# A change to a kernel

A Trainium2 kernel in Tile. Each change is traced through the code before it is run; then its result is given, and at the end why.

## The inputs

From the reference program:

~~~python
D_MODEL = 2048
BATCH = 1
SEQ = 256
DEPTH = 1
A_HEADS = 8
A_HEAD_DIM = 128
A_WIDTH = A_HEADS * A_HEAD_DIM
MOBA_BLOCK = 256
MOBA_TOPK = 3
MOBA_QBLOCK = 64
R_HEADS = 4
R_QK_DIM = 256
R_V_DIM = 512
R_QK_WIDTH = R_HEADS * R_QK_DIM
R_V_WIDTH = R_HEADS * R_V_DIM
R_CHUNK = 256
_FF_RAW = -(-8 * D_MODEL // 3)
D_FF = -(-_FF_RAW // 256) * 256
EPS = 1e-6
SEQ_ALIGN = 256
kernel_name = "moba_retention_gated_hybrid"
_drawn_inputs = setup_inputs
def setup_inputs(seed: int = 0) -> dict:
    key = jax.random.key(seed)
    ks = jax.random.split(key, 12)
    _, in_cols = _split_points()
    f32 = jnp.float32
    def w(k, shape, fan_in):
        return jax.random.normal(k, shape, f32) * (fan_in ** -0.5)
    def gain(k, shape):
        return 1.0 + 0.02 * jax.random.normal(k, shape, f32)
    return {
        "x": jax.random.normal(ks[0], (BATCH, SEQ, D_MODEL), f32),
        "w_in": w(ks[1], (DEPTH, D_MODEL, in_cols), D_MODEL),
        "w_o_attn": w(ks[2], (DEPTH, A_WIDTH, D_MODEL), A_WIDTH),
        "w_o_ret": w(ks[3], (DEPTH, R_V_WIDTH, D_MODEL), R_V_WIDTH),
        "w_out": w(ks[4], (DEPTH, D_MODEL, D_MODEL), D_MODEL),
        "q_norm": gain(ks[5], (DEPTH, A_HEAD_DIM)),
        "k_norm": gain(ks[6], (DEPTH, A_HEAD_DIM)),
        "norm_mix": gain(ks[7], (DEPTH, D_MODEL)),
        "norm_ffn": gain(ks[8], (DEPTH, D_MODEL)),
        "w_ffn_in": w(ks[9], (DEPTH, D_MODEL, 2 * D_FF), D_MODEL),
        "w_ffn_out": w(ks[10], (DEPTH, D_FF, D_MODEL), D_FF),
    }
def setup_inputs(seed=0):
    import zlib
    import numpy as np
    out = dict(_drawn_inputs(seed))
    spreads = {}
    factors = {'q_norm': 8.0, 'k_norm': 8.0, 'norm_mix': 3.675, 'norm_ffn': 4.09}
    for name, (base, spread) in spreads.items():
        noise = np.random.default_rng([zlib.crc32(name.encode()), seed]).standard_normal(out[name].shape)
        drawn = base * np.exp(spread * noise) if base else spread * noise
        out[name] = __import__('jax').numpy.asarray(drawn.astype(out[name].dtype))
    for name, factor in factors.items():
        out[name] = (out[name] * factor).astype(out[name].dtype)
    return out
~~~

## The kernel

This version passes the check below.

~~~python
import math
from contextlib import ExitStack
import concourse.bass as bass
import concourse.tile as tile
from concourse import mybir
from concourse._compat import with_exitstack
from concourse.masks import make_identity
F32 = mybir.dt.float32
F32R = mybir.dt.float32r
AF = mybir.ActivationFunctionType
ALU = mybir.AluOpType
AX = mybir.AxisListType
PSUM = bass.MemoryType.PSUM
P = 128
S = 256
NB = S // P
D = 2048
NK = D // P
NC = 512
AH, AD = 8, 128
RH, RD, RV = 4, 256, 512
FF = 5632
NJ = FF // NC
NF = FF // P
EPS = 1e-6
FAR = 1e30
LOAD_KT = 4
PARTS = (3, 3, 3, 2)
PLAIN = (0, 2, 4, 6, 9)
FIRST = 4
WARM = 9
SPLIT_KT = 2
LOAD_AHEAD = 8
SPLIT_AHEAD = 3
MOVE = 9
@with_exitstack
def hybrid_layer_kernel(ctx, tc, xt, x, w_in, w_oa, w_or, w_out, qg, kg, gm, gf, w_fi, w_fo, out):
    nc = tc.nc
    const = ctx.enter_context(tc.tile_pool(name="const", bufs=1))
    big = ctx.enter_context(tc.tile_pool(name="big", bufs=1))
    wp = ctx.enter_context(tc.tile_pool(name="wp", bufs=1))
    ep = ctx.enter_context(tc.tile_pool(name="ep", bufs=1))
    sp = ctx.enter_context(tc.tile_pool(name="sp", bufs=1))
    dr = ctx.enter_context(tc.tile_pool(name="dr", bufs=1, space=bass.MemoryType.DRAM))
    att_scope = ExitStack()
    at = att_scope.enter_context(tc.tile_pool(name="at", bufs=1))
    ps = ctx.enter_context(tc.tile_pool(name="ps", bufs=1, space=PSUM))
    count = [0]
    def nm(s):
        count[0] += 1
        return f"{s}_{count[0]}"
    def unit(dt=F32R, shape=(P, 2048)):
        return big.tile(list(shape), dt, tag="u", bufs=14, name=nm("u"))
    def pair():
        return ep.tile([P, NB, NC], F32, tag="e", bufs=5, name=nm("e"))
    def small(w):
        return sp.tile([P, w], F32, tag="s", bufs=24, name=nm("s"))
    def bank():
        return ps.tile([P, NC], F32, tag="sd", bufs=4, name=nm("sd"))
    def split(hi, lo, src, scale=None):
        if scale is None:
            nc.scalar.activation(hi, src, AF.Copy)
            nc.vector.tensor_tensor(lo, src, hi, op=ALU.subtract)
        else:
            nc.scalar.activation(hi, src, AF.Copy, scale=scale)
            nc.vector.scalar_tensor_tensor(lo, src, scale, hi, op0=ALU.mult, op1=ALU.subtract)
    def mm3(o, lhs, rhs, start=True, stop=True):
        (lh, ll), (rh, rl) = lhs, rhs
        nc.tensor.matmul(o, lh, rh, start=start, stop=False)
        nc.tensor.matmul(o, lh, rl, start=False, stop=False)
        nc.tensor.matmul(o, ll, rh, start=False, stop=stop)
    def rsqrt(a, w):
        r = small(w)
        t = small(w)
        nc.scalar.activation(r, a, AF.Sqrt)
        nc.vector.reciprocal(r, r)
        nc.vector.tensor_tensor(t, r, r, op=ALU.mult)
        nc.vector.tensor_tensor(t, t, a, op=ALU.mult)
        nc.vector.tensor_scalar(t, t, -0.5, 1.5, op0=ALU.mult, op1=ALU.add)
        nc.vector.tensor_tensor(r, r, t, op=ALU.mult)
        return r
    groups = []
    raws = {}
    extra = []
    def raw_tile(key, small_=False):
        if small_:
            raws[key] = extra[0].tile([P, SPLIT_KT, NC], F32, tag="raw2", bufs=4, name=nm("raw"))
        else:
            raws[key] = wp.tile([P, LOAD_KT, NC], F32, tag="raw", bufs=3, name=nm("raw"))
        return raws[key]
    newest = {}
    def traced():
        return nc.cur_bb.bb.instructions[-1]
    def split_weights(hi, lo, src):
        nc.scalar.activation(hi, src, AF.Copy)
        newest["hi"] = traced()
        nc.vector.tensor_tensor(lo, src, hi, op=ALU.subtract)
        newest["lo"] = traced()
    def in_turn(fn, *a):
        with tc.issue_after(newest["hi"]), tc.issue_after(newest["lo"]):
            fn(*a)
    def wparts():
        return [wp.tile([P, SPLIT_KT, NC], F32R, tag=x, bufs=SPLIT_AHEAD + 1, name=nm("w" + x)) for x in ("hi", "lo")]
    def load_tiles(t, k0, step, w, kts, a, ln):
        n = len(kts)
        d = kts[1] - kts[0] if n > 1 else 1
        src = w[kts[0] * P:(kts[-1] + 1) * P, a:a + ln].rearrange("(k p) n -> p k n", p=P)[:, ::d, :]
        nc.sync.dma_start(t[:, k0:k0 + (n - 1) * step + 1:step, :], src)
    def plain(w, cols, kts, lhs, evac, before=None, load_kt=LOAD_KT, end=0.0):
        ci = nm("c")
        st = {}
        begin = not groups
        out_groups = []
        def load(i):
            if (ci, i) in raws:
                return
            t = raw_tile((ci, i), load_kt == SPLIT_KT)
            step = 1 if begin and i < FIRST else SPLIT_KT if begin else load_kt
            n_all = len(kts[i:i + load_kt])
            for k in range(0, n_all, step):
                kk = kts[i + k:i + min(k + step, n_all)]
                c0 = 0
                for a, ln in cols:
                    load_tiles(t[:, :, c0:c0 + ln], k, 1, w, kk, a, ln)
                    c0 += ln
                if begin:
                    load_xt(kk[0], len(kk))
        def split_(j, n):
            if begin:
                for k in range(n):
                    split_xt(j + k)
            hi, lo = st[j] = wparts()
            o = j % load_kt
            split_weights(hi[:, 0:n, :], lo[:, 0:n, :], raws[ci, j - o][:, o:o + n, :])
        def mm(j, n):
            if j == 0:
                if before:
                    before()
                st["acc"] = [ps.tile([P, NC], F32, tag="pm", bufs=4, name=nm("pm")) for _ in range(NB)]
            hi, lo = st.pop(j)
            for b in range(NB):
                bs = slice(b * P, (b + 1) * P)
                for i in range(n):
                    lh, ll = lhs(kts[j + i])
                    mm3(st["acc"][b], (lh[:, bs], ll[:, bs]), (hi[:, i, :], lo[:, i, :]),
                        start=j + i == 0, stop=j + i == len(kts) - 1)
            if j + n == len(kts):
                evac(st.pop("acc"))
        j = 0
        while j < len(kts):
            n = 1 if begin and j < FIRST else SPLIT_KT
            out_groups.append((lambda i=j - j % load_kt: load(i), lambda j=j, n=n: split_(j, n), lambda j=j, n=n: mm(j, n), 2, 2.72,
                               1.22 + (end if j + n == len(kts) else 0)))
            j += n
        return out_groups
    def strassen(w, ca, cb, evac):
        ci = nm("c")
        st = {}
        k1 = lambda kk: kk // 2 * 4 + kk % 2
        out_groups = []
        def sd():
            return ps.tile([P, NC], F32, tag="sd", bufs=4, name=nm("sd"))
        def pm():
            return ps.tile([P, NC], F32, tag="pm", bufs=4, name=nm("pm"))
        def first_load(i, n):
            if (ci, i, n) not in raws:
                k = k1(4 * i + 2 * n)
                load_tiles(raw_tile((ci, i, n), True), 0, 1, w, [k, k + 1], ca, NC)
        def first_split(i, n):
            hi, lo = st["f", i, n] = wparts()
            split_weights(hi, lo, raws[ci, i, n])
        def first_mm(i, n):
            if i == 0 and n == 0:
                st["P"] = pm()
            hi, lo = st.pop(("f", i, n))
            for k in range(2):
                kk = 4 * i + 2 * n + k
                mm3(st["P"], lhs_s("A11", kk), (hi[:, k, :], lo[:, k, :]), start=kk == 0, stop=kk == NK // 2 - 1)
            if i == 1 and n == 1:
                st["c"] = pair()
                nc.scalar.activation(st["c"][:, 0, :], st.pop("P"), AF.Copy)
        def load(kk):
            if (ci, "m", kk) in raws:
                return
            t = raw_tile((ci, "m", kk))
            k = k1(kk)
            load_tiles(t, 0, 3, w, [k, k + 2], ca, NC)
            load_tiles(t, 1, 1, w, [k, k + 2], cb, NC)
        def split_(kk, g):
            t = raws[ci, "m", kk]
            hi, lo = st[kk, g] = wparts()
            if g == 0:
                nc.vector.tensor_tensor(t[:, 0:2, :], t[:, 0:3:2, :], t[:, 1:2, :].to_broadcast([P, 2, NC]), op=ALU.add)
                split_weights(hi, lo, t[:, 2:4, :])
                nc.vector.tensor_tensor(t[:, 2, :], t[:, 0, :], t[:, 2, :], op=ALU.add)
                nc.vector.tensor_tensor(t[:, 3, :], t[:, 2, :], t[:, 3, :], op=ALU.add)
            elif g == 1:
                split_weights(hi, lo, t[:, 0:2, :])
            else:
                split_weights(hi, lo, t[:, 2:4, :])
        def mm(kk, g):
            if kk == 0 and g == 0:
                for x in "YTWZ":
                    st[x] = sd()
                for x in "XV":
                    st[x] = pm()
            hi, lo = st.pop((kk, g))
            todo = ((("S4", "T"), ("A12", "Y")), (("S1", "W"), ("S3", "V")), (("S2", "X"), ("A22", "Z")))[g]
            for i, (a, x) in enumerate(todo):
                mm3(st[x], lhs_s(a, kk), (hi[:, i, :], lo[:, i, :]), start=kk == 0, stop=kk == NK // 2 - 1)
            if kk == NK // 2 - 1 and g == 2:
                evac(st)
        for i in range(2):
            for n in range(2):
                out_groups.append((lambda i=i, n=n: first_load(i, n), lambda i=i, n=n: first_split(i, n), lambda i=i, n=n: first_mm(i, n), 1, 1.36, 1.22))
        for kk in range(NK // 2):
            for g in range(3):
                out_groups.append((lambda kk=kk: load(kk), lambda kk=kk, g=g: split_(kk, g), lambda kk=kk, g=g: mm(kk, g), 1, 1.36,
                                   3.82 if g == 0 else 8.2 if kk == NK // 2 - 1 and g == 2 else 1.22))
        return out_groups
    def mixed(a, b, lead, tail):
        r = b[:lead]
        b, end = b[lead:len(b) - tail], b[len(b) - tail:]
        share = sum(g[5] for g in a + b) / sum(g[4] for g in a + b)
        late = 0.0
        a, b = list(a), list(b)
        while a or b:
            g = (b if b and (late > 0 or not a) else a).pop(0)
            late += g[5] - share * g[4]
            r.append(g)
        return r + end
    jobs = []
    now = [0]
    def later(d, fn, *a):
        count[0] += 1
        jobs.append((now[0] + 2 * d, count[0], fn, a))
    def run_jobs(upto):
        while True:
            due = [j for j in jobs if j[0] <= upto]
            if not due:
                return
            j = min(due, key=lambda j: j[:2])
            jobs.remove(j)
            j[2](*j[3])
    g_mix = const.tile([P, NK], F32, name="g_mix")
    g_ffn = const.tile([P, NK], F32, name="g_ffn")
    nc.gpsimd.dma_start(g_mix, gm)
    zero = const.tile([P, NC], mybir.dt.bfloat16, name="zero")
    nc.vector.memset(zero, 0.0)
    warm = small(4)
    nc.scalar.activation(warm, zero[:, 0:4], AF.Copy)
    wb = bank()
    for _ in range(WARM):
        nc.tensor.matmul(wb, zero[:, 0:P], zero, start=True, stop=True)
    xtv = xt.rearrange("p (k s) -> p k s", s=S)
    hT = [(unit(shape=(P, 8, S)), unit(shape=(P, 8, S))) for _ in range(2)]
    xraw = {}
    def load_xt(kt, n):
        if kt % 4 == 0:
            xraw[kt // 4] = pair().rearrange("p b (k s) -> p (b k) s", s=S)
        nc.sync.dma_start(xraw[kt // 4][:, kt % 4:kt % 4 + n, :], xtv[:, kt:kt + n, :])
    def split_xt(kt):
        h, l = hT[kt // 8]
        split(h[:, kt % 8, :], l[:, kt % 8, :], xraw[kt // 4][:, kt % 4, :], scale=g_mix[:, kt:kt + 1])
    def lhs_h(kt):
        h, l = hT[kt // 8]
        return h[:, kt % 8, :], l[:, kt % 8, :]
    ident = at.tile([P, P], F32, name="ident")
    rel = at.tile([P, 3 * P], F32, name="rel")
    dec = at.tile([P, RH, S], F32, name="dec")
    gqk = const.tile([P, 2], F32, name="gqk")
    rstd = const.tile([P, NB], F32, name="rstd")
    rstd_q = const.tile([P, NB], F32, name="rstd_q")
    rstd_n = const.tile([P, NB], F32, name="rstd_n")
    rstd_c = const.tile([P, NB], F32, name="rstd_c")
    rstd2 = const.tile([P, NB], F32, name="rstd2")
    ss = const.tile([P, NB], F32, name="ss")
    ss2 = const.tile([P, NB, 4], F32, name="ss2")
    def build_consts():
        nc.gpsimd.dma_start(g_ffn, gf)
        nc.gpsimd.dma_start(gqk[:, 0:1], qg)
        nc.gpsimd.dma_start(gqk[:, 1:2], kg)
        make_identity(nc, ident)
        nc.gpsimd.iota(rel[:, 0:P], pattern=[[-1, P]], base=0, channel_multiplier=1, allow_small_or_imprecise_dtypes=True)
        nc.gpsimd.iota(rel[:, P:3 * P], pattern=[[-1, 2 * P]], base=P, channel_multiplier=1, allow_small_or_imprecise_dtypes=True)
        nc.gpsimd.affine_select(out=rel[:, 0:P], in_=rel[:, 0:P], compare_op=ALU.is_ge, fill=FAR, base=0,
                                pattern=[[-1, P]], channel_multiplier=1)
        nc.gpsimd.affine_select(out=rel[:, P:3 * P], in_=rel[:, P:3 * P], compare_op=ALU.is_ge, fill=FAR, base=P,
                                pattern=[[-1, 2 * P]], channel_multiplier=1)
        d = pair()[:, 0, 0:S]
        nc.gpsimd.iota(d, pattern=[[1, S]], base=0, channel_multiplier=-1, allow_small_or_imprecise_dtypes=True)
        for h in range(RH):
            nc.scalar.activation(dec[:, h, :], d, AF.Exp, scale=math.log(1.0 - 2.0 ** (-5.0 - h)))
            nc.gpsimd.affine_select(out=dec[:, h, :], in_=dec[:, h, :], compare_op=ALU.is_ge, fill=0.0, base=0,
                                    pattern=[[1, S]], channel_multiplier=-1)
    xrow = {}
    def load_x():
        for b in range(NB):
            xrow[b] = unit(F32)
            nc.sync.dma_start(xrow[b], x[b * P:(b + 1) * P, :])
    def stats():
        for b in range(NB):
            t = unit(F32)
            nc.scalar.activation(t, xrow[b], AF.Square, accum_out=ss[:, b:b + 1])
        a = small(NB)
        nc.vector.tensor_scalar(a, ss, 1.0 / D, EPS, op0=ALU.mult, op1=ALU.add)
        r = rsqrt(a, NB)
        nc.vector.tensor_copy(rstd, r)
        nc.vector.tensor_scalar(rstd_q, r, AD ** -0.5, None, op0=ALU.mult)
        nc.vector.tensor_tensor(rstd_n, r, r, op=ALU.mult)
        nc.vector.tensor_scalar(rstd_c, rstd_n, RD ** -0.5, None, op0=ALU.mult)
        nc.vector.tensor_scalar(rstd_n, rstd_n, 1.0 / AD, None, op0=ALU.mult)
        xrow.clear()
        nc.gpsimd.tensor_tensor(gqk[:, 0:1], gqk[:, 0:1], gqk[:, 1:2], op=ALU.mult)
    def split4(hi, lo, src, scale, i):
        k = slice(2 * i, 2 * i + 2)
        if isinstance(scale, list):
            for j in (2 * i, 2 * i + 1):
                split(hi[:, j, :], lo[:, j, :], src[:, j, :], scale[j])
        else:
            split(hi[:, k, :], lo[:, k, :], src[:, k, :], scale)
    def transposed(d, tok, hi, lo, scale=None):
        raw = pair().rearrange("p b (k s) -> p (b k) s", s=S)
        for f in range(4):
            later(d + f, transposed_rows, tok, raw, f)
        for i in range(2):
            later(d + 4 + i, split4, hi, lo, raw, scale, i)
    def moved(d, tok, hi, lo, gains=None, sums=None, direct=False):
        raw = pair().rearrange("p b c -> p (b c)").rearrange("p (q b k t) -> p q b k t", q=4, b=NB, t=32)
        if not direct:
            later(d, moved_rows, tok, pair(), raw)
            later(d + MOVE, in_turn, moved_split, raw, hi, lo, gains, sums)
        else:
            for f in range(4):
                later(d + f, direct_rows, tok, raw, f)
            later(d + 4, in_turn, moved_split, raw, hi, lo, gains, sums)
    def moved_read(d, raw):
        nc.gpsimd.dma_start(raw.rearrange("p q b k t -> p q (b k t)"), d.rearrange("q p x -> p q x"))
    def direct_rows(tok, raw, f):
        for q in range(4):
            i = tok[q * 32:(q + 1) * 32].rearrange("p b (k f) -> p b k f", f=P)
            nc.vector.transpose(raw[f * 32:(f + 1) * 32, q], i[:, :, :, f * 32:(f + 1) * 32])
    def moved_rows(tok, tr, raw):
        tr = tr.rearrange("p b c -> p (b c)")
        o = tr.rearrange("p (g b k t) -> p b k g t", g=4, b=NB, t=32)
        i = tok.rearrange("p b (k g t) -> p b k g t", g=4, t=32)
        for b in range(NB):
            nc.vector.transpose(o[:, b], i[:, b])
        d = dr.tile([4, P, 2 * P], F32, tag="d", bufs=4, name=nm("d"))
        for q in range(4):
            nc.gpsimd.dma_start(d[q].rearrange("(g j) x -> j g x", j=32),
                            tr[q * 32:(q + 1) * 32].rearrange("j (g x) -> j g x", g=4))
        later(3, moved_read, d, raw)
    def moved_split(raw, hi, lo, gains, sums):
        tiles = raw.rearrange("p q b k t -> p b k q t")
        if gains is not None:
            for k in range(4):
                nc.scalar.activation(raw[:, :, :, k], raw[:, :, :, k], AF.Copy, scale=gains[k])
            f = pair().rearrange("p b (f k s) -> p (b f) k s", f=2, s=P)
            sum_forms(lambda h, b: tiles[:, b, 2 * h:2 * h + 2], f)
        for b in range(NB):
            split(*[x.rearrange("p k (b q t) -> p b k q t", b=NB, t=32)[:, b] for x in (hi, lo)], tiles[:, b])
        if gains is not None:
            split(*sums, f)
    def sum_forms(a, f):
        f = [f[:, i].rearrange("p k (q t) -> p k q t", t=32) for i in range(4)]
        nc.vector.tensor_tensor(f[0], a(0, 1), a(1, 1), op=ALU.subtract)
        nc.vector.tensor_tensor(f[2], a(0, 0), a(0, 1), op=ALU.subtract)
        nc.vector.tensor_tensor(f[1], f[0], a(0, 0), op=ALU.subtract)
        nc.vector.tensor_tensor(f[3], f[1], a(1, 0), op=ALU.add)
    def transposed_rows(tok, raw, f):
        o = raw[f * 32:(f + 1) * 32].rearrange("p k (b q t) -> p b k q t", b=NB, t=32)
        for q in range(4):
            i = tok[q * 32:(q + 1) * 32].rearrange("p b (k f) -> p b k f", f=P)
            nc.vector.transpose(o[:, :, :, q, :], i[:, :, :, f * 32:(f + 1) * 32])
    oaT = [unit(shape=(P, AH, S)) for _ in range(2)]
    def lhs_oa(kt):
        return oaT[0][:, kt, :], oaT[1][:, kt, :]
    att = {}
    def ev_qk(a, is_k):
        def f(pm):
            A = att.setdefault(a, {})
            tok = pair()
            ssq = small(NB * 4)
            for b in range(NB):
                nc.scalar.activation(tok[:, b, :], pm[b], AF.Copy)
            q2 = pair()
            nc.vector.tensor_tensor(q2, tok, tok, op=ALU.mult)
            nc.vector.tensor_reduce(ssq, q2.rearrange("p b (h d) -> p (b h) d", d=AD), axis=AX.X, op=ALU.add)
            for b in range(NB):
                nc.vector.tensor_scalar(ssq[:, b * 4:(b + 1) * 4], ssq[:, b * 4:(b + 1) * 4],
                                        rstd_n[:, b:b + 1], EPS, op0=ALU.mult, op1=ALU.add)
            r = rsqrt(ssq, NB * 4)
            rr = sp.tile([P, NB * 4], F32, tag="rr", bufs=4, name=nm("rr"))
            for b in range(NB):
                nc.vector.tensor_scalar(rr[:, b * 4:(b + 1) * 4], r[:, b * 4:(b + 1) * 4],
                                        (rstd if is_k else rstd_q)[:, b:b + 1], None, op0=ALU.mult)
            if is_k:
                t3 = tok.rearrange("p b (h d) -> p (b h) d", d=AD)
                nc.vector.tensor_tensor(t3, t3, rr.unsqueeze(2).to_broadcast([P, NB * 4, AD]), op=ALU.mult)
            else:
                A["rq"] = rr
            u = unit(shape=(P, 2, 4, S))
            A["k" if is_k else "q"] = u
            transposed(3 if is_k else 2, tok, u[:, 0], u[:, 1], gqk[:, 0:1] if is_k else None)
        return f
    def ev_va(a):
        def f(pm):
            A = att[a]
            u = unit(shape=(P, 2, NB, NC))
            for b in range(NB):
                split(u[:, 0, b, :], u[:, 1, b, :], pm[b], rstd[:, b:b + 1])
            A["v"] = u
            for h in range(4):
                later(2 + 2 * h, att_scores, a, h)
        return f
    def att_scores(a, h):
        A = att[a]
        hh = a * 4 + h
        e = pair()
        bias = e[:, 0, 0:3 * P]
        nc.gpsimd.tensor_scalar(bias, rel, -(0.5 ** (hh + 1)), None, op0=ALU.mult)
        q, k = A["q"], A["k"]
        t = bank()
        for b in range(NB):
            o = t[:, b * P:b * P + (b + 1) * P]
            mm3(o, (q[:, 0, h, b * P:(b + 1) * P], q[:, 1, h, b * P:(b + 1) * P]),
                (k[:, 0, h, 0:(b + 1) * P], k[:, 1, h, 0:(b + 1) * P]))
        p = e[:, 1, 0:3 * P]
        mx = small(2)
        sm = small(2)
        for b in range(NB):
            c = slice(b * P, b * P + (b + 1) * P)
            nc.vector.scalar_tensor_tensor(p[:, c], t[:, c], A["rq"][:, b * 4 + h:b * 4 + h + 1], bias[:, c],
                                           op0=ALU.mult, op1=ALU.add)
            nc.vector.tensor_reduce(mx[:, b:b + 1], p[:, c], axis=AX.X, op=ALU.max)
        nc.vector.tensor_scalar(mx, mx, -1.0, None, op0=ALU.mult)
        for b in range(NB):
            c = slice(b * P, b * P + (b + 1) * P)
            nc.scalar.activation(p[:, c], p[:, c], AF.Exp, bias=mx[:, b:b + 1], accum_out=sm[:, b:b + 1])
        nc.vector.reciprocal(sm, sm)
        for b in range(NB):
            c = slice(b * P, b * P + (b + 1) * P)
            nc.vector.tensor_scalar(p[:, c], p[:, c], sm[:, b:b + 1], None, op0=ALU.mult)
        later(4, att_t, a, h, p)
    def att_t(a, h, p):
        t = bank()
        for i, c in enumerate((0, 1, 2)):
            nc.tensor.transpose(t[:, i * P:(i + 1) * P], p[:, c * P:(c + 1) * P], ident)
        pt = [at.tile([P, 3 * P], F32R, tag="pt", bufs=4, name=nm("pt")) for _ in range(2)]
        split(pt[0], pt[1], t[:, 0:3 * P])
        later(2, att_pv, a, h, pt)
    def att_pv(a, h, pt):
        v = att[a]["v"]
        hs = slice(h * AD, (h + 1) * AD)
        t = bank()
        mm3(t[:, 0:S], (v[:, 0, 0, hs], v[:, 1, 0, hs]), (pt[0][:, 0:S], pt[1][:, 0:S]), stop=False)
        mm3(t[:, P:S], (v[:, 0, 1, hs], v[:, 1, 1, hs]), (pt[0][:, S:3 * P], pt[1][:, S:3 * P]), start=False)
        hh = a * 4 + h
        split(oaT[0][:, hh, :], oaT[1][:, hh, :], t[:, 0:S])
    orT = {}
    def lhs_or(kt):
        h, l = orT[kt // 8]
        return h[:, kt % 8, :], l[:, kt % 8, :]
    ret = {}
    def ev_rqk(h):
        def f(pm):
            R = ret.setdefault(h, {})
            tok = pair()
            for b in range(NB):
                nc.scalar.activation(tok[:, b, :], pm[b], AF.Copy)
            u = unit(shape=(P, 2, 4, S))
            R["qk"] = u
            transposed(2, tok, u[:, 0], u[:, 1])
        return f
    def ev_rv(h):
        def f(pm):
            R = ret[h]
            u = unit(shape=(P, 2, NB, NC))
            for b in range(NB):
                split(u[:, 0, b, :], u[:, 1, b, :], pm[b])
            R["v"] = u
            later(1, ret_inner, h)
        return f
    def ret_inner(h):
        u = ret[h]["qk"]
        t = bank()
        for j in range(NB):
            o = t[:, 0:S] if j == 0 else t[:, S:S + P]
            for d in range(2):
                mm3(o, (u[:, 0, 2 + d, j * P:(j + 1) * P], u[:, 1, 2 + d, j * P:(j + 1) * P]),
                    (u[:, 0, d, j * P:S], u[:, 1, d, j * P:S]), start=(d == 0), stop=(d == 1))
        p = pair()[:, 0, 0:3 * P]
        for j in range(NB):
            c = slice(0, S) if j == 0 else slice(S, S + P)
            nc.vector.scalar_tensor_tensor(p[:, c], t[:, c], rstd_c[:, j:j + 1], dec[:, h, 0:S - j * P],
                                           op0=ALU.mult, op1=ALU.mult)
        pt = [at.tile([P, 3 * P], F32R, tag="pt", bufs=4, name=nm("pt")) for _ in range(2)]
        split(pt[0], pt[1], p)
        later(2, ret_out, h, pt)
    def ret_out(h, pt):
        v = ret[h]["v"]
        y = pair()
        st = small(NB * 6)
        mv = sp.tile([P, NB, 2], F32, tag="mv", bufs=4, name=nm("mv"))
        for b in range(NB):
            t = bank()
            for j in range(b + 1):
                c = slice(b * P, (b + 1) * P) if j == 0 else slice(S, S + P)
                mm3(t, (pt[0][:, c], pt[1][:, c]), (v[:, 0, j, :], v[:, 1, j, :]), start=(j == 0), stop=(j == b))
            e = y[:, b, :]
            nc.scalar.activation(e, t, AF.Copy, scale=rstd[:, b:b + 1])
            nc.vector.bn_stats(st[:, b * 6:(b + 1) * 6], e)
            nc.vector.bn_aggr(mv[:, b, :], st[:, b * 6:(b + 1) * 6])
        va = small(NB)
        nc.vector.tensor_scalar(va, mv[:, :, 1], EPS, None, op0=ALU.add)
        r = rsqrt(va, NB)
        for b in range(NB):
            nc.vector.tensor_scalar(y[:, b, :], y[:, b, :], mv[:, b, 0:1], r[:, b:b + 1], op0=ALU.subtract, op1=ALU.mult)
        ret[h]["y"] = y
    def ev_gr(h):
        def f(pm):
            y = ret[h]["y"]
            t = pair()
            for b in range(NB):
                nc.scalar.activation(t[:, b, :], pm[b], AF.Silu, scale=rstd[:, b:b + 1])
            nc.vector.tensor_tensor(y, y, t, op=ALU.mult)
            if h % 2 == 0:
                orT[h // 2] = [unit(shape=(P, 8, S)) for _ in range(2)]
            hi, lo = orT[h // 2]
            k = slice(h % 2 * 4, h % 2 * 4 + 4)
            moved(1, y, hi[:, k, :], lo[:, k, :])
        return f
    gates = {}
    def ev_gate(n, which):
        def f(pm):
            t = pair()
            for b in range(NB):
                nc.scalar.activation(t[:, b, :], pm[b], AF.Sigmoid, scale=rstd[:, b:b + 1])
            gates[n, which] = t
        return f
    def ev_o(n, which):
        def f(pm):
            t = gates[n, which]
            for b in range(NB):
                nc.vector.tensor_tensor(t[:, b, :], pm[b], t[:, b, :], op=ALU.mult)
            if which == "r":
                ta = gates.pop((n, "a"))
                gates.pop((n, "r"))
                nc.vector.tensor_tensor(t, t, ta, op=ALU.add)
                if n % 2 == 0:
                    mT[n // 2] = [unit(shape=(P, 8, S)) for _ in range(2)]
                hi, lo = mT[n // 2]
                k = slice(n % 2 * 4, n % 2 * 4 + 4)
                moved(0 if n == 3 else 1, t, hi[:, k, :], lo[:, k, :], direct=n == 3)
        return f
    mT = {}
    def lhs_m(kt):
        h, l = mT[kt // 8]
        return h[:, kt % 8, :], l[:, kt % 8, :]
    x1T = {}
    x1 = {}
    def load_x_cols(n):
        def f():
            x1[n] = pair()
            nc.sync.dma_start(x1[n], x[:, n * NC:(n + 1) * NC].rearrange("(b p) n -> p b n", p=P))
        return f
    def ev_out(n):
        def f(pm):
            xc = x1.pop(n)
            t = pair()
            for b in range(NB):
                nc.vector.tensor_tensor(xc[:, b, :], pm[b], xc[:, b, :], op=ALU.add)
                nc.scalar.activation(t[:, b, :], xc[:, b, :], AF.Square, accum_out=ss2[:, b, n:n + 1])
            nc.sync.dma_start(out[:, n * NC:(n + 1) * NC].rearrange("(b p) n -> p b n", p=P), xc)
            if n % 2 == 0:
                x1T[n // 2] = [unit(shape=(P, 8, S)) for _ in range(2)]
                sT[n // 2] = [unit(shape=(P, 2, 4, 2, P)) for _ in range(2)]
            hi, lo = x1T[n // 2]
            k = slice(n % 2 * 4, n % 2 * 4 + 4)
            moved((1, 1, 2, 0)[n], xc, hi[:, k, :], lo[:, k, :], [g_ffn[:, n * 4 + j:n * 4 + j + 1] for j in range(4)],
                  [x[:, n % 2] for x in sT[n // 2]], n > 1)
            if n == 3:
                a = small(NB)
                nc.vector.tensor_reduce(a, ss2, axis=AX.X, op=ALU.add)
                nc.vector.tensor_scalar(a, a, 1.0 / D, EPS, op0=ALU.mult, op1=ALU.add)
                r = rsqrt(a, NB)
                nc.vector.tensor_copy(rstd2, r)
        return f
    def lhs_x1(kt):
        h, l = x1T[kt // 8]
        return h[:, kt % 8, :], l[:, kt % 8, :]
    sT = {}
    def lhs_s(which, kk):
        if which[0] == "S":
            return [t[:, kk // 2 % 2, int(which[1]) - 1, kk % 2, :] for t in sT[kk // 4]]
        b, h = int(which[1]) - 1, int(which[2]) - 1
        return [t[:, b * P:(b + 1) * P] for t in lhs_x1(kk // 2 * 4 + 2 * h + kk % 2)]
    hid = {}
    sil = {}
    def ev_g(j):
        def f(pm):
            t = pair()
            for b in range(NB):
                nc.scalar.activation(t[:, b, :], pm[b], AF.Silu, scale=rstd2[:, b:b + 1])
            sil[j] = t
        return f
    def ev_u(j):
        def f(pm):
            t = sil.pop(j)
            for b in range(NB):
                nc.vector.scalar_tensor_tensor(t[:, b, :], pm[b], rstd2[:, b:b + 1], t[:, b, :], op0=ALU.mult, op1=ALU.mult)
            hidden(j, t)
        return f
    def hidden(j, t):
        hid[j] = unit(shape=(P, 2, 4, S))
        moved(1, t, hid[j][:, 0], hid[j][:, 1], direct=j == NJ - 1)
    def ev_gu(j):
        def f(st):
            c = st["c"]
            sl = pair()
            h = pair()
            add, sub = ALU.add, ALU.subtract
            tt = nc.vector.tensor_tensor
            def gate(b):
                nc.scalar.activation(sl[:, b, :], sl[:, b, :], AF.Silu, scale=rstd2[:, b:b + 1])
            def step0():
                tt(c[:, 1, :], st["X"], c[:, 0, :], op=add)
                tt(sl[:, 0, :], st["Y"], c[:, 0, :], op=add)
                gate(0)
            def step1():
                tt(h[:, 1, :], st["V"], c[:, 1, :], op=add)
                tt(sl[:, 1, :], st["Z"], h[:, 1, :], op=add)
                gate(1)
            def step2():
                tt(c[:, 1, :], st["W"], c[:, 1, :], op=sub)
                tt(h[:, 1, :], st["W"], h[:, 1, :], op=sub)
                tt(h[:, 0, :], st["T"], c[:, 1, :], op=add)
            def step3():
                for b in range(NB):
                    nc.vector.scalar_tensor_tensor(h[:, b, :], h[:, b, :], rstd2[:, b:b + 1], sl[:, b, :], op0=ALU.mult, op1=ALU.mult)
                hidden(j, h)
            step0()
            later(0.5, step1)
            later(1, step2)
            later(2, step3)
        return f
    def lhs_hid(kt):
        return hid[kt // 4][:, 0, kt % 4, :], hid[kt // 4][:, 1, kt % 4, :]
    def ev_fo(n):
        def f(pm):
            t = pair()
            for b in range(NB):
                nc.scalar.activation(t[:, b, :], pm[b], AF.Copy)
                nc.gpsimd.dma_start(out[b * P:(b + 1) * P, n * NC:(n + 1) * NC], t[:, b, :], accum_op=ALU.add)
        return f
    so_far = {}
    def load_out_cols(n):
        def f():
            so_far[n] = pair()
            nc.sync.dma_start(so_far[n], out[:, n * NC:(n + 1) * NC].rearrange("(b p) n -> p b n", p=P))
        return f
    def ev_fo_last(n):
        def f(pm):
            t = so_far.pop(n)
            for b in range(NB):
                nc.vector.tensor_tensor(t[:, b, :], pm[b], t[:, b, :], op=ALU.add)
                nc.sync.dma_start(out[b * P:(b + 1) * P, n * NC:(n + 1) * NC], t[:, b, :])
        return f
    K = list(range(NK))
    one = lambda a: [(a, NC)]
    for a in range(2):
        groups += plain(w_in, one(a * NC), K, lhs_h, ev_qk(a, False))
        groups += plain(w_in, one(1024 + a * NC), K, lhs_h, ev_qk(a, True))
        groups += plain(w_in, one(2048 + a * NC), K, lhs_h, ev_va(a))
    for h in range(RH):
        groups += plain(w_in, [(3072 + h * RD, RD), (4096 + h * RD, RD)], K, lhs_h, ev_rqk(h))
        groups += plain(w_in, one(5120 + h * RV), K, lhs_h, ev_rv(h))
        groups += plain(w_in, one(7168 + h * RV), K, lhs_h, ev_gr(h))
    for n in range(4):
        groups += plain(w_in, one(9216 + n * NC), K, lhs_h, ev_gate(n, "a"))
        groups += plain(w_in, one(11264 + n * NC), K, lhs_h, ev_gate(n, "r"))
        groups += plain(w_oa, one(n * NC), list(range(AH)), lhs_oa, ev_o(n, "a"))
        groups += plain(w_or, one(n * NC), K, lhs_or, ev_o(n, "r"))
    for n in range(4):
        groups += plain(w_out, one(n * NC), K, lhs_m, ev_out(n), before=load_x_cols(n))
    n_mix = len(groups)
    j0 = 0
    fo = []
    for p in PARTS + (0,):
        heavy, light = [], []
        for j in range(j0, j0 + p):
            if j in PLAIN:
                light += plain(w_fi, one(j * NC), K, lhs_x1, ev_g(j), load_kt=SPLIT_KT, end=0.7) + plain(w_fi, one(FF + j * NC), K, lhs_x1, ev_u(j), load_kt=SPLIT_KT, end=4.2)
            else:
                heavy += strassen(w_fi, j * NC, FF + j * NC, ev_gu(j))
        groups += mixed(heavy, light + fo, 8 if j0 == 0 else 0, 8 if j0 + p == NJ and p else 0)
        fo = []
        for n in range(4):
            last = j0 + p == NJ
            fo += plain(w_fo, one(n * NC), list(range(4 * j0, 4 * (j0 + p))), lhs_hid, ev_fo_last(n) if last else ev_fo(n),
                        before=load_out_cols(n) if last else None, load_kt=SPLIT_KT, end=0.0)
        j0 += p
    NG = len(groups)
    for g in range(NG + SPLIT_AHEAD):
        for gg in range(g, min(g + (LOAD_AHEAD if g < n_mix else 14), NG)):
            groups[gg][0]()
        if g == 5:
            build_consts()
        if g == 7:
            load_x()
        if g == 11:
            stats()
        if g < NG:
            groups[g][1]()
        m = g - SPLIT_AHEAD
        if m < 0:
            continue
        now[0] += groups[m][3]
        if m == n_mix - 20:
            att_scope.close()
            extra.append(ctx.enter_context(tc.tile_pool(name="extra", bufs=1)))
        groups[m][2]()
        run_jobs(now[0])
    assert not jobs
def kernel(x, w_in, w_o_attn, w_o_ret, w_out, q_norm, k_norm, norm_mix, norm_ffn, w_ffn_in, w_ffn_out):
    import numpy as np
    import concourse.bacc as bacc
    from concourse.bass_utils import run_bass_kernel_spmd
    c = np.ascontiguousarray
    x2 = np.asarray(x)[0]
    arrays = {
        "xt": c(x2.T.reshape(NK, P, S).transpose(1, 0, 2).reshape(P, NK * S)),
        "x": c(x2),
        "w_in": c(np.asarray(w_in)[0]),
        "w_oa": c(np.asarray(w_o_attn)[0]),
        "w_or": c(np.asarray(w_o_ret)[0]),
        "w_out": c(np.asarray(w_out)[0]),
        "qg": c(np.asarray(q_norm).reshape(AD, 1)),
        "kg": c(np.asarray(k_norm).reshape(AD, 1)),
        "gm": c(np.asarray(norm_mix).reshape(NK, P).T),
        "gf": c(np.asarray(norm_ffn).reshape(NK, P).T),
        "w_fi": c(np.asarray(w_ffn_in)[0]),
        "w_fo": c(np.asarray(w_ffn_out)[0]),
    }
    nc = bacc.Bacc("TRN2", target_bir_lowering=False, num_devices=1)
    args = [nc.dram_tensor(f"in_{k}", a.shape, mybir.dt.from_np(a.dtype), kind="ExternalInput").ap()
            for k, a in arrays.items()]
    args.append(nc.dram_tensor("out_0", (S, D), F32, kind="ExternalOutput").ap())
    with tile.TileContext(nc) as tc:
        hybrid_layer_kernel(tc, *args)
    r = run_bass_kernel_spmd(nc, [{f"in_{k}": a for k, a in arrays.items()}], core_ids=[0])
    return r.results[0]["out_0"].reshape(1, S, D)
~~~

## The check

Each version is built for the chip and then run in the instruction-level simulator with its race detector on. The run must end, and the outputs must be finite and agree with the reference within bounds. A version can fail by a data race, a semaphore race, a deadlock, NaN or inf, wrong values, a read of memory that it has not written, or a refusal by the build. The simulator fills memory that was never written with NaN and refuses most reads of bytes that still belong to an earlier tile. Tile gives a tile its slot at its first write; tiles of one tag take their slots in the order in which the code first writes them, while other ready work may be reordered; a deadlock over slots is found when the kernel is built.

## Change 1, to the kernel above

~~~diff
--- before.py
+++ after.py
@@ -332,8 +332,8 @@
             later(d + MOVE, in_turn, moved_split, raw, hi, lo, gains, sums)
         else:
             for f in range(4):
-                later(d + f, direct_rows, tok, raw, f)
-            later(d + 4, in_turn, moved_split, raw, hi, lo, gains, sums)
+                later(d + f, in_turn, direct_rows, tok, raw, f)
+            later(d + 5, in_turn, moved_split, raw, hi, lo, gains, sums)
     def moved_read(d, raw):
         nc.gpsimd.dma_start(raw.rearrange("p q b k t -> p q (b k t)"), d.rearrange("q p x -> p q x"))
     def direct_rows(tok, raw, f):
@@ -560,6 +560,12 @@
         return h[:, kt % 8, :], l[:, kt % 8, :]
     x1T = {}
     x1 = {}
+    def norm2():
+        a = small(NB)
+        nc.vector.tensor_reduce(a, ss2, axis=AX.X, op=ALU.add)
+        nc.vector.tensor_scalar(a, a, 1.0 / D, EPS, op0=ALU.mult, op1=ALU.add)
+        r = rsqrt(a, NB)
+        nc.vector.tensor_copy(rstd2, r)
     def load_x_cols(n):
         def f():
             x1[n] = pair()
@@ -581,11 +587,7 @@
             moved((1, 1, 2, 0)[n], xc, hi[:, k, :], lo[:, k, :], [g_ffn[:, n * 4 + j:n * 4 + j + 1] for j in range(4)],
                   [x[:, n % 2] for x in sT[n // 2]], n > 1)
             if n == 3:
-                a = small(NB)
-                nc.vector.tensor_reduce(a, ss2, axis=AX.X, op=ALU.add)
-                nc.vector.tensor_scalar(a, a, 1.0 / D, EPS, op0=ALU.mult, op1=ALU.add)
-                r = rsqrt(a, NB)
-                nc.vector.tensor_copy(rstd2, r)
+                later(6, norm2)
         return f
     def lhs_x1(kt):
         h, l = x1T[kt // 8]
~~~

### Trace

1. The diff by hunk.
 - `moved`, direct branch: the four `direct_rows` jobs now go through `in_turn`, and `moved_split` moves from `d + 4` to `d + 5`. Tags touched are "e" (`raw`, `tok`, `f`) and "u" (the hi/lo targets).
 - New `norm2`: the five statements that reduce `ss2` and write `rstd2`, using tag "s".
 - `ev_out`, n == 3: that inline block becomes `later(6, norm2)`.

2. Time base. `later` stores `now[0] + 2 * d`. A plain group adds 2 to `now`, a strassen group adds 1. The loop adds the tick, calls `groups[m][2]()`, then `run_jobs(now[0])`, so a job due at tick t is traced after the matmuls of the group that reaches t. Let T be the tick of `ev_out(3)`.

3. Is `rstd2` read before `norm2` writes it? `norm2` is due at T+12. After `w_out` comes `mixed(heavy, light + fo, 8, 0)`, whose first 8 groups are those of `ev_g(0)`: 16 k tiles at `SPLIT_KT` 2 make exactly 8 groups. They run at T+2, T+4, ... T+16, and the evacuation is in the eighth. The first reader, `scale=rstd2[:, b:b + 1]` in `ev_g(0)`, is traced at T+16, while `norm2` is traced at T+12. `ev_u(0)` and `ev_gu(1)` come after the lead. The write precedes every read, by two groups.

4. Is `norm2` given complete inputs? `ss2[:, b, n:n + 1]` is written by the four `ev_out` calls, the last at T, and nothing rewrites it. `rsqrt` takes two "s" tiles beside `a`, three of 24, with no other "s" user between T and T+12. All operands are small SBUF tiles, as before.

5. `x1T` for n = 3. d is 0, so `direct_rows` are due at T, T+2, T+4, T+6, and the split moves from T+8 to T+10. It fills k tiles 12..15. The `ev_g(0)` groups start at j = 0 (T+2), 2 (T+4), 4 (T+6), 6 (T+8), 8 (T+10), 10 (T+12), 12 (T+14). The first read of tile 12 is at T+14, after T+10. For n = 2, issued at T-16 with d = 2, the split moves from T-4 to T-2, and tile 8 is read at T+10. The sums in `sT[1]` are written by the same jobs, and strassen groups read them only after T+16.

6. `ev_o(3, "r")` at tick U: d = 0, split at U+10, k tiles 12..15 of `mT`. `w_out` n = 0 reads tile 12 at U+14. This also holds, with one whole group to spare.

7. The last hidden block, j = 10. `ev_gu(10)` evacuates at W, and `step3` runs at W+4, or W+5 if a plain group steps over it. `moved(1, ..., direct=True)` then splits 12 ticks later, at W+16 or W+17. At least the tail of 8 plain groups follows W, reaching W+16. The final `fo` groups cover tiles 36..43: 36 no earlier than W+18, 38 no earlier than W+20, 40 no earlier than W+22. `hid[10]` starts at tile 40, so the split comes first. The job drains well before the end: `fo` has 4 groups for each of 4 columns, so `assert not jobs` holds.

8. Tag "e", 5 slots: does the longer life of `raw` exceed them?
 - Near T-12: the split of n = 1 uses `raw1` and `f`, with `xc2` and `x1[3]` live, making four. Its job was queued earlier than the direct row job due at the same tick, so it runs first. Counting `raw2` as well would give five.
 - At T-2: `raw2`, `f`, `xc3`, three tiles.
 - At T+10: `raw3` and `f`. `sil[0]` is not written until T+16.
 - At U+10: `raw`, `x1[0]`, and no `f`, because gains is None.
 - At W+16: `raw10`, possibly `raw9`, and one `ev_fo` tile. `so_far[0]` arrives at W+18 at the earliest. `h`, `sl` and `c` are finished by then.
 No point asks for a sixth slot.

9. Tag "u", 14 slots. At T-2 the live set is `mT` 4, `x1T[0]` and `sT[0]` 4, and the new `x1T[1]` and `sT[1]` 4, which is 12. Near the end `x1T` and `sT` 8, `hid[6..8]` 3, `hid[9]` and `hid[10]` make at most 13. The shift of two ticks moves no other first write past these.

10. Can the new ordering edges form a cycle? `direct_rows` contains only Vector transposes, so the edge from `newest["lo"]` applies and the one from `newest["hi"]` finds no ScalarE instruction. At matmul index m, the newest `lo` belongs to group m+3, traced before this job. It needs a `wlo` slot of 4, released by the matmuls of group m-1, already traced. It needs its raw weight load, whose slot is freed by splits of earlier groups. Those matmuls need operands and PSUM banks freed by evacuations traced before the job. None needs the transposes being queued. Every target of an edge is earlier in code order, and when splits stop past NG, `newest` just stays on the last one. The question of a slot deadlock closes here.

11. Data ordering of the delayed work. The edges are only additional; the true dependencies from `tok` to `raw` to hi/lo remain in tile accesses. `raw` is fully written by four `direct_rows`, f = 0..3 covering partitions 0..127, before `moved_split` reads it. In `transpose` the shapes and 32-partition blocks are unchanged. The Trainium skill says VectorE is strict FIFO but that this does not make a same-engine read after write safe; here the dependency waits are generated from the tracked accesses, which this change leaves visible.

12. Names and signatures. `in_turn(fn, *a)` receives `direct_rows, tok, raw, f`; `norm2` takes no arguments. It closes over `ss2`, `rstd2` and `small`, all bound before it is called. `att_scope.close()` at `n_mix - 20` touches no tile of these jobs.

13. Weighing. No read is placed ahead of its writer, no tag overfills, and no edge points forward. The riskiest new access is the `rstd2` read in `ev_g(0)`, closed by `later(6, norm2)` landing at T+12 against T+16; next is `x1T` tile 12 at T+14 against T+10. The forecast is that the version passes, with residual risk in scheduling around the new edges.

Verdict before the run: it passes the check (chance of passing: 92 in 100).

### Result

The version passed the check.

## Why change 1 passed

A near version read memory that it had not written, or went out of bounds:

~~~text
RuntimeError: Attempt to read data for sbuf tensor rstd2_107 (id: 22) accessed memory that's uninitialized
~~~

From that version to this one:

~~~diff
--- before.py
+++ after.py
@@ -588,5 +588,5 @@
                   [x[:, n % 2] for x in sT[n // 2]], n > 1)
             if n == 3:
-                later(8, norm2)
+                later(6, norm2)
         return f
     def lhs_x1(kt):
~~~

The tightest spot is `rstd2`. Its write used to stand inline in `ev_out`; now it is the job `norm2`, while its first reader, `scale=rstd2[:, b:b + 1]` in `ev_g(0)`, stays where it was.

Let T be the tick of the last `ev_out`. `later` makes a job due at `now[0] + 2 * d`. The lead of 8 plain groups, two ticks each, is the whole first gate product, so `ev_g(0)` is traced inside `groups[m][2]()` at T+16.

With `later(6, norm2)` the write is traced at T+12, two groups earlier. With `later(8, norm2)` the job is due at T+16 itself, and the loop calls `groups[m][2]()` before `run_jobs(now[0])`. The read of `rstd2` then comes first in code order, so no dependency can make it wait for a write traced later. That fits the near version's message, which names `rstd2_107` as uninitialized; it does not name the reader, which is likely the Silu in `ev_g(0)`.

The deciding rule comes from the code (loop order and tick arithmetic), and the message confirms it. The delayed direct split also holds: T+10 against the first read of k tile 12 at T+14.

On a chip. No chip run of this version is shown, and a pass in the simulator leaves that open.

The trace in hindsight. Step 3 decided it, with T+12 against T+16; the loop order it needs is in step 2. Step 7 has one false step: "or W+5 if a plain group steps over it". Block 10 is the last strassen product, so only plain groups of two ticks follow; `step3` runs at W+4 exactly and the split at W+16, never W+17. The margin to tile 40, at W+22 or later, only grows. The pass settles the doubts over the "e" and "u" slots and over the added `in_turn` edges as far as the build and simulator go.

To carry over. When an inline write becomes a delayed job, count the ticks to its first reader and check whether, on an equal tick, the loop traces the reader's group before it runs the due jobs.
